# Gated token-mixing block, squared-ReLU MLP by seven-product multiplication, final normalisation

A Trainium2 kernel in raw Bass, and a series of changes to it. Each change is traced through the code, then its result is given.

The kernel handles four blocks of 512 tokens through normalisation, GELU, gated mixing and a residual, then 16 MLP cycles of seven products each, and a final normalisation. SP loads operands into four-slot rings; the scalar engine makes the high part of each split and the vector engine the low part; the tensor engine accumulates three passes in eight PSUM banks. The pool computes every `rstd` and, between those calls, runs 40 jobs through the one buffer `job`, which form sums of weight quarters (`wsum`) and of data quarters (second half of `xs`) in DRAM. It also stores `a2s` and loads the residual rows. Ordering between engines is by hand-counted semaphores, and each engine's stream is in program order, so a pool job that waits holds up every `rstd` and store behind it.

## The inputs

The reference program's inputs, by name, type and shape:

~~~text
x: float32 [1, 2048, 1024]
norm_mix_g: float32 [1, 1024]
norm_mlp_g: float32 [1, 1024]
final_g: float32 [1024]
a_w_in: float32 [1, 1024, 2048]
a_v_g: float32 [1, 1024]
a_w_s: float32 [1, 8, 128, 128]
a_b_s: float32 [1, 8, 128]
a_w_out: float32 [1, 1024, 1024]
b_w_in: float32 [0, 1024, 3072]
b_conv_w: float32 [0, 3, 1, 1024]
b_w_out: float32 [0, 1024, 1024]
c_w_in: float32 [0, 1024, 1024]
c_w_grp: float32 [0, 4, 256, 256]
c_scale: float32 [0, 1024]
d_w_in: float32 [0, 1024, 2760]
d_kv_g: float32 [0, 128]
d_w_uv: float32 [0, 16, 128, 64]
d_w_out: float32 [0, 1024, 1024]
mlp_w1: float32 [1, 1024, 4096]
mlp_w2: float32 [1, 4096, 1024]
~~~

## The kernel

This version passes the check below. Parts that the changes do not touch are left out, as marked.

~~~python
from contextlib import ExitStack
import concourse.bass as bass
from concourse import mybir
ALU = mybir.AluOpType
ACT = mybir.ActivationFunctionType
F32 = mybir.dt.float32
F32R = mybir.dt.float32r
BF16 = mybir.dt.bfloat16
P = 128
N = 512
EPS = 1e-6
SLOTS = 4
HI, LO = 0, 1
PASSES = ((HI, HI), (HI, LO), (LO, HI))
STEPS = 7
A11, A12, A21, A22, S2, S4, S3, S1 = range(8)
ACT_OPERAND = (A11, A12, S2, S1, S3, S4, A22)
B11, B12, B21, B22, T2, T1, T4, T3 = range(8)
WT_OPERAND = (B11, B21, T2, T1, T3, B22, T4)
def build(nc: bass.Bass, x, norm_mix_g, norm_mlp_g, final_g, a_w_in, a_v_g, a_w_s, a_b_s, a_w_out,
          mlp_w1, mlp_w2, out):
    _, L, D = x.shape
    F = mlp_w1.shape[2]
    G = a_w_s.shape[1]
    KD = D // P
    TT = N // P
    KU = 4
    BLOCKS = L // N
    PAIRS = BLOCKS // 2
    CHUNKS = F // (2 * N)
    assert D == 2 * N and G == KD == 8 and a_w_s.shape[2] == P and KU * P == N
    assert L == 4 * N and F == 4 * D
    UV, UU, UO, UNITS = 0, 4, 8, 12
    FIRST = BLOCKS * UNITS
    UP = PAIRS * CHUNKS
    CYCLES = 2 * UP
    LAST = CYCLES * STEPS
    x_v = x.rearrange("a (b t p) d -> (a b) p t d", t=TT, p=P)
    out_v = out.rearrange("a (b t p) d -> (a b) p t d", t=TT, p=P)
    w_in_v = a_w_in.rearrange("a (k p) f -> p (a k) f", p=P)
    w_out_v = a_w_out.rearrange("a (k p) f -> p (a k) f", p=P)
    w1_v = mlp_w1.rearrange("a (h k p) (c f) -> c p (a h) k f", p=P, k=KU, f=2 * N)
    w2_v = mlp_w2.rearrange("a (c h k p) f -> c p (a h) k f", p=P, k=KU, h=2)
    wsum = nc.dram_tensor("wsum", [2 * CHUNKS, P, 4, KU * N], F32, kind="Internal").ap()
    xs = nc.dram_tensor("xs", [PAIRS, P, 8, KU * N], F32, kind="Internal").ap()
    a2s = nc.dram_tensor("a2s", [UP, P, STEPS, KU * N], F32, kind="Internal").ap()
    x1s = nc.dram_tensor("x1s", [BLOCKS, P, TT, D], F32, kind="Internal").ap()
    ROW = 4 * D
    HALF = KD * N * 4
    at = [(nc.sbuf_base + 31) // 32 * 32]
    def region(nbytes):
        start = at[0]
        at[0] += nbytes
        return start
    def sb(name, shape, dt, offset):
        return nc.alloc_sbuf_tensor_at(name, shape, dt, offset=offset)
    UNIT = KU * N * 4
    ring = region(2 * SLOTS * UNIT)
    AB = [region(2 * HALF) for _ in range(2)]
    C1, C2, X1, R = (region(HALF) for _ in range(4))
    w_raw = [sb(f"w_raw{s}", [P, KU, N], F32, ring + 2 * s * UNIT) for s in range(SLOTS)]
    w_lo = [sb(f"w_lo{s}", [P, KU, N], F32R, ring + 2 * s * UNIT) for s in range(SLOTS)]
    w_hi = [sb(f"w_hi{s}", [P, KU, N], F32R, ring + (2 * s + 1) * UNIT) for s in range(SLOTS)]
    def pair(name, shape, start):
        return [sb(f"{name}_{n}", shape, F32R, start + i * HALF) for i, n in enumerate(("hi", "lo"))]
    hT = [pair(f"hT{r}", [P, KD, N], AB[r]) for r in range(2)]
    yT = [pair(f"yT{r}", [P, KD, N], AB[r]) for r in range(2)]
    vn = [pair(f"vn{r}", [P, TT, D], AB[1 - r]) for r in range(2)]
    x1T = [sb(f"x1T{q}", [P, KD, N], F32, AB[q % 2] if q < BLOCKS - 1 else R) for q in range(BLOCKS)]
    xin = sb("xin", [P, TT, D], F32, C1)
    vf = sb("vf", [P, TT, D], F32, C1)
    uT = sb("uT", [P, KD, N], F32, C2)
    x1n = sb("x1n", [P, TT, D], F32, C2)
    x1 = sb("x1", [P, TT, D], F32, X1)
    bias_rows = sb("bias_rows", [P, G, P], F32, R)
    wsT = [sb(f"wsT_{n}", [P, G, P], F32R, R + (1 + i) * 4 * G * P) for i, n in enumerate(("hi", "lo"))]
    biased = sb("biased", [P, 2, N], F32, R + 3 * 4 * G * P)
    ws_raw = sb("ws_raw", [P, G, P], F32, AB[1])
    gain_rows = sb("gain_rows", [3 * KD, P], F32, AB[1] + 4 * G * P)
    a_at = [AB[s // 2] + s % 2 * 2 * UNIT for s in range(SLOTS)]
    a_raw = [sb(f"a_raw{s}", [P, KU, N], F32, a_at[s]) for s in range(SLOTS)]
    a_lo = [sb(f"a_lo{s}", [P, KU, N], F32R, a_at[s]) for s in range(SLOTS)]
    a_hi = [sb(f"a_hi{s}", [P, KU, N], F32R, a_at[s] + UNIT) for s in range(SLOTS)]
    c11 = sb("c11", [P, KU, N], F32, C1)
    c12 = sb("c12", [P, KU, N], F32, C1 + UNIT)
    c22 = sb("c22", [P, KU, N], F32, X1)
    r21 = sb("r21", [P, KU, N], F32, X1 + UNIT)
    sums = [sb(f"sums{s}", [P, STEPS, N], F32, (C2, R)[s]) for s in range(2)]
    Y = [sb("Y0", [P, 2 * TT, D], F32, C1), sb("Y1", [P, 2 * TT, D], F32, X1)]
    job = sb("job", [P, 4, N], F32, region(4 * N * 4))
    final_g_rows = sb("final_g_rows", [P, D], F32, at[0] - 4 * N * 4)
    ident = sb("ident", [P, P], F32, region(4 * P))
    gains = sb("gains", [P, 3 * KD], F32, region(4 * 3 * KD))
    g_mix, g_mlp, g_v = (gains[:, i * KD:(i + 1) * KD] for i in range(3))
    junk = sb("junk", [P, D], BF16, region(2 * D))
    minus_half = sb("minus_half", [P, 2 * TT], F32, region(32))
    eps = sb("eps", [P, 2 * TT], F32, region(32))
    def stat(name):
        return sb(name, [P, 2 * TT], F32, region(32))
    x_sq, x_ms, x_rstd = stat("x_sq"), stat("x_ms"), stat("x_rstd")
    v_sq, v_ms, v_rstd = stat("v_sq"), stat("v_ms"), stat("v_rstd")
    x1_sq, x1_ms, x1_rstd = stat("x1_sq"), stat("x1_ms"), stat("x1_rstd")
    o_sq, o_ms, o_rstd = stat("o_sq"), stat("o_ms"), stat("o_rstd")
    assert at[0] <= nc.sbuf_usable_end, (at[0], nc.sbuf_usable_end)
    def f32(ap):
        return ap.bitcast(F32)
    with ExitStack() as ctx:
        BANK = [[ctx.enter_context(nc.psum_tensor(f"bank{s}{j}", [P, N], F32)) for j in range(4)]
                for s in range(2)]
        def sem(name):
            return ctx.enter_context(nc.semaphore(name))
        w_loaded = [sem(f"w_loaded{s}") for s in range(SLOTS)]
        w_hi_done, w_ready = sem("w_hi_done"), sem("w_ready")
        a_loaded = [sem(f"a_loaded{s}") for s in range(SLOTS)]
        a_hi_done, a_ready = sem("a_hi_done"), sem("a_ready")
        products = sem("products")
        mix_done, xT_done, x1T_done = sem("mix_done"), sem("xT_done"), sem("x1T_done")
        gains_loaded, ws_loaded = sem("gains_loaded"), sem("ws_loaded")
        bias_loaded, final_g_loaded = sem("bias_loaded"), sem("final_g_loaded")
        ident_zero, ident_done = sem("ident_zero"), sem("ident_done")
        half_done, ws_masked = sem("half_done"), sem("ws_masked")
        gains_T, gains_done = sem("gains_T"), sem("gains_done")
        ws_T, wsT_hi_done, wsT_done = sem("ws_T"), sem("wsT_hi_done"), sem("wsT_done")
        xin_loaded = [sem(f"xin_loaded{t}") for t in range(TT)]
        x1_loaded = sem("x1_loaded")
        squares = sem("squares")
        x_ms_done, x_rstd_done = sem("x_ms_done"), sem("x_rstd_done")
        xn_ready = sem("xn_ready")
        hT_hi_done, hT_ready = sem("hT_hi_done"), sem("hT_ready")
        v_gelu, u_gelu = sem("v_gelu"), sem("u_gelu")
        v_ms_done, v_rstd_done = sem("v_ms_done"), sem("v_rstd_done")
        v_hi_done, v_ready = sem("v_hi_done"), sem("v_ready")
        mix_read, y_done = sem("mix_read"), sem("y_done")
        y_hi_done, y_ready = sem("y_hi_done"), sem("y_ready")
        x1_attn, x1_stored = sem("x1_attn"), sem("x1_stored")
        x1_ms_done, x1_rstd_done = sem("x1_ms_done"), sem("x1_rstd_done")
        x1n_ready, x1T_copied, x1T_stored = sem("x1n_ready"), sem("x1T_copied"), sem("x1T_stored")
        job_loaded, job_step, job_stored = sem("job_loaded"), sem("job_step"), sem("job_stored")
        act_read, dve_read = sem("act_read"), sem("dve_read")
        first_half, second_half = sem("first_half"), sem("second_half")
        a2_stored = [sem(f"a2_stored{s}") for s in range(2)]
        Y_loaded = [sem(f"Y_loaded{h}") for h in range(2 * PAIRS)]
        o_ms_done, o_rstd_done = sem("o_ms_done"), sem("o_rstd_done")
        out_ready, early_stored, stored = sem("out_ready"), sem("early_stored"), sem("stored")
        def number(q, h):
            return q * UNITS + h
        def done(w, j=3):
            return 4 * w + j + 1
        def x_squares(q):
            return (3 * q - 1) * TT if q else 0
        def v_squares(q):
            return (3 * q + 1) * TT
        def x1_squares(q):
            return v_squares(q) + (2 if q < BLOCKS - 1 else 1) * TT
        def o_squares(b):
            return x1_squares(BLOCKS - 1) + TT + b * 2 * TT
        def banks_read(g, j, by_act):
            n = sum(4 for i in range(g) if read_by_act(i) == by_act)
            return n + j + 1
        def read_by_act(g):
            return g < UP * STEPS and g % STEPS in (0, 2, 3, 6)
        w1_jobs = [("w", c, k) for c in range(CHUNKS) for k in range(KU)]
        w2_jobs = [("w", CHUNKS + c, k) for c in range(CHUNKS) for k in range(KU)]
        s_jobs = [[("s", b, k) for k in range(KU)] for b in range(PAIRS)]
        jobs = w1_jobs[:15] + s_jobs[0] + w1_jobs[15:] + s_jobs[1] + w2_jobs
        def sums_stored(kind, index):
            return 16 * (jobs.index((kind, index, KU - 1)) + 1)
        block = ctx.enter_context(nc.Block())
        @block.sync
        def _(sp):
            def load_w(w, src):
                if w >= SLOTS:
                    sp.wait_ge(products, done(w - SLOTS))
                sp.dma_start(w_raw[w % SLOTS][:, :, :], src).then_inc(w_loaded[w % SLOTS], 16)
            def unit(q, h):
                half = slice((h % 2) * KU, (h % 2 + 1) * KU)
                if h < UO:
                    c = (D if h < UU else 0) + (h // 2 % 2) * N
                    load_w(number(q, h), w_in_v[:, half, c:c + N])
                else:
                    c = (h - UO) // 2 * N
                    load_w(number(q, h), w_out_v[:, half, c:c + N])
            def input_tiles(q):
                for t in range(TT):
                    sp.dma_start(xin[:, t, :], x_v[q][:, t, :]).then_inc(xin_loaded[t], 16)
            def weight_operand(g):
                n, i = g // STEPS, g % STEPS
                chunk = n % CHUNKS + (CHUNKS if n >= UP else 0)
                op = WT_OPERAND[i]
                if op < T2:
                    src = (w1_v[chunk] if n < UP else w2_v[chunk - CHUNKS])
                    src = src[:, op // 2, :, op % 2 * N:(op % 2 + 1) * N]
                else:
                    sp.wait_ge(job_stored, sums_stored("w", chunk))
                    src = wsum[chunk][:, op - T2, :].rearrange("p (k f) -> p k f", f=N)
                load_w(FIRST + g, src)
            def data_operand(g):
                n, i = g // STEPS, g % STEPS
                op = ACT_OPERAND[i]
                if g >= SLOTS:
                    sp.wait_ge(products, done(FIRST + g - SLOTS))
                elif g < 2:
                    sp.wait_ge(mix_done, BLOCKS * G)
                else:
                    sp.wait_ge(products, done(FIRST - 1))
                if n < UP:
                    b = n // CHUNKS
                    if op < S2:
                        sp.wait_ge(x1T_stored, 16 * 4 * (b + 1))
                    else:
                        sp.wait_ge(job_stored, sums_stored("s", b))
                    src = xs[b][:, op, :]
                else:
                    for s in range(2):
                        sp.wait_ge(a2_stored[s], 16 * 2 * (n - UP + 1))
                    src = a2s[n - UP][:, i, :]
                sp.dma_start(a_raw[g % SLOTS][:, :, :], src.rearrange("p (k f) -> p k f", f=N))\
                    .then_inc(a_loaded[g % SLOTS], 16)
            input_tiles(0)
            unit(0, 0)
            sp.dma_start(ws_raw[:, :, :], a_w_s.rearrange("a g t s -> t (a g) s")).then_inc(ws_loaded, 16)
            for h in range(1, SLOTS):
                unit(0, h)
            sp.dma_start(bias_rows[:, :, :], a_b_s.partition_broadcast(P).rearrange("p a g t -> p (a g) t"))\
                .then_inc(bias_loaded, 16)
            sp.dma_start(x1[:, :, :], x_v[0]).then_inc(x1_loaded, 16)
            for q in range(BLOCKS):
                for h in range(SLOTS, 9):
                    unit(q, h)
                if q < BLOCKS - 1:
                    sp.wait_ge(v_ready, q * TT + TT)
                    input_tiles(q + 1)
                for h in range(9, UNITS):
                    unit(q, h)
                if q < BLOCKS - 1:
                    for h in range(SLOTS):
                        unit(q + 1, h)
                else:
                    for g in range(2):
                        weight_operand(g)
                        data_operand(g)
                    weight_operand(2)
                sp.wait_ge(x1_attn, (q + 1) * 2 * TT)
                sp.dma_start(x1s[q], x1[:, :, :]).then_inc(x1_stored, 16)
                if q < BLOCKS - 1:
                    sp.wait_ge(x1_stored, 16 * (q + 1))
                    sp.wait_ge(x1n_ready, (q + 1) * TT)
                    sp.dma_start(x1[:, :, :], x_v[q + 1]).then_inc(x1_loaded, 16)
            data_operand(2)
            for g in range(3, LAST):
                weight_operand(g)
                data_operand(g)
            for t in range(2 * TT):
                sp.wait_ge(out_ready, 2 * TT + t + 1)
                sp.dma_start(out_v[2 + t // TT][:, t % TT, :], Y[1][:, t, :]).then_inc(stored, 16)
            sp.wait_ge(early_stored, 16 * 2 * TT)
            sp.wait_ge(stored, 16 * 2 * TT)
        @block.gpsimd
        def _(pool):
            pool.memset(ident[:, :], 0.0).then_inc(ident_zero, 1)
            pool.wait_ge(ident_zero, 1)
            pool.affine_select(out=ident[:, :], in_=ident[:, :], compare_op=ALU.not_equal, fill=1.0,
                               base=0, pattern=[[-1, P]], channel_multiplier=1).then_inc(ident_done, 1)
            pool.memset(minus_half[:, :], -0.5).then_inc(half_done, 1)
            pool.memset(eps[:, :], EPS).then_inc(half_done, 1)
            pool.wait_ge(half_done, 2)
            def rstd(sq, before, ms, ms_done, r, r_done, n, tiles=TT):
                for t in range(tiles):
                    pool.wait_ge(squares, before + t + 1)
                    pool.tensor_tensor(ms[:, t:t + 1], sq[:, t:t + 1], eps[:, t:t + 1], ALU.add)\
                        .then_inc(ms_done, 1)
                    pool.wait_ge(ms_done, n * tiles + t + 1)
                    pool.tensor_tensor(r[:, t:t + 1], ms[:, t:t + 1], minus_half[:, t:t + 1], ALU.pow)\
                        .then_inc(r_done, 1)
            def add_up(n):
                kind, index, k = jobs[n]
                if n:
                    pool.wait_ge(job_stored, 16 * n)
                if kind == "w":
                    src = (w1_v[index] if index < CHUNKS else w2_v[index - CHUNKS])[:, :, k, :]
                    pool.dma_start(job[:, :, :].rearrange("p (h f) n -> p h (f n)", h=2), src)\
                        .then_inc(job_loaded, 16)
                else:
                    pool.wait_ge(x1T_stored, 16 * 4 * (index + 1))
                    pool.dma_start(job[:, :, :], xs[index][:, 0:4, k * N:(k + 1) * N]).then_inc(job_loaded, 16)
                pool.wait_ge(job_loaded, 16 * (n + 1))
                q0, q1, q2, q3 = (job[:, i, :] for i in range(4))
                s = 4 * n
                if kind == "w":
                    pool.tensor_tensor(q3, q3, q1, ALU.subtract).then_inc(job_step, 1)
                    pool.wait_ge(job_step, s + 1)
                    pool.tensor_tensor(q1, q1, q0, ALU.subtract).then_inc(job_step, 1)
                    pool.wait_ge(job_step, s + 2)
                    pool.tensor_tensor(q0, q3, q0, ALU.add).then_inc(job_step, 1)
                    pool.wait_ge(job_step, s + 3)
                    pool.tensor_tensor(q2, q2, q0, ALU.subtract).then_inc(job_step, 1)
                else:
                    pool.tensor_tensor(q3, q2, q3, ALU.add).then_inc(job_step, 1)
                    pool.wait_ge(job_step, s + 1)
                    pool.tensor_tensor(q2, q0, q2, ALU.subtract).then_inc(job_step, 1)
                    pool.wait_ge(job_step, s + 2)
                    pool.tensor_tensor(q0, q3, q0, ALU.subtract).then_inc(job_step, 1)
                    pool.wait_ge(job_step, s + 3)
                    pool.tensor_tensor(q1, q1, q0, ALU.subtract).then_inc(job_step, 1)
                pool.wait_ge(job_step, s + 4)
                to = wsum[index][:, :, k * N:(k + 1) * N] if kind == "w" else xs[index][:, 4:8, k * N:(k + 1) * N]
                pool.dma_start(to, job[:, :, :]).then_inc(job_stored, 16)
            rstd(x_sq, x_squares(0), x_ms, x_ms_done, x_rstd, x_rstd_done, 0)
            pool.wait_ge(ws_loaded, 16)
            pool.affine_select(out=ws_raw[:, :, :], in_=ws_raw[:, :, :], compare_op=ALU.is_ge, fill=0.0,
                               base=0, pattern=[[0, G], [-1, P]], channel_multiplier=1)\
                .then_inc(ws_masked, 1)
            n = 0
            def next_jobs(count):
                nonlocal n
                for _ in range(count):
                    if n < len(jobs):
                        add_up(n)
                        n += 1
            for q in range(BLOCKS):
                next_jobs(2)
                rstd(v_sq, v_squares(q), v_ms, v_ms_done, v_rstd, v_rstd_done, q)
                next_jobs(1)
                if q < BLOCKS - 1:
                    rstd(x_sq, x_squares(q + 1), x_ms, x_ms_done, x_rstd, x_rstd_done, q + 1)
                next_jobs(2)
                rstd(x1_sq, x1_squares(q), x1_ms, x1_ms_done, x1_rstd, x1_rstd_done, q)
            for c in range(UP):
                next_jobs(3 if 2 <= c < 6 else 2)
                for j in range(KU):
                    pool.wait_ge(second_half, 6 * (KU * c + j + 1))
                    pool.wait_ge(first_half, 4 * (KU * c + j + 1))
                    pool.dma_start(a2s[c].rearrange("p i (k f) -> p i k f", f=N)[:, :, j, :],
                                   sums[j % 2][:, :, :]).then_inc(a2_stored[j % 2], 16)
            every = 16 * 2 * UP
            pool.dma_start(Y[0][:, 0:TT, :], x1s[0]).then_inc(Y_loaded[0], 16)
            pool.wait_ge(a2_stored[0], every)
            pool.dma_start(Y[0][:, TT:2 * TT, :], x1s[1]).then_inc(Y_loaded[1], 16)
            pool.dma_start(final_g_rows[:, :], final_g.partition_broadcast(P)).then_inc(final_g_loaded, 16)
            pool.dma_start(Y[1][:, 0:TT, :], x1s[2]).then_inc(Y_loaded[2], 16)
            pool.wait_ge(a2_stored[1], every)
            pool.dma_start(Y[1][:, TT:2 * TT, :], x1s[3]).then_inc(Y_loaded[3], 16)
            for b in range(PAIRS):
                rstd(o_sq, o_squares(b), o_ms, o_ms_done, o_rstd, o_rstd_done, b, 2 * TT)
                if b == 0:
                    for t in range(2 * TT):
                        pool.wait_ge(out_ready, t + 1)
                        pool.dma_start(out_v[t // TT][:, t % TT, :], Y[0][:, t, :]).then_inc(early_stored, 16)
        @block.scalar
        def _(act):
            def split_w(w):
                act.wait_ge(w_loaded[w % SLOTS], 16 * (w // SLOTS + 1))
                act.activation(w_hi[w % SLOTS][:, :, :], w_raw[w % SLOTS][:, :, :], ACT.Copy)\
                    .then_inc(w_hi_done, 1)
            def split_a(g):
                act.wait_ge(a_loaded[g % SLOTS], 16 * (g // SLOTS + 1))
                act.activation(a_hi[g % SLOTS][:, :, :], a_raw[g % SLOTS][:, :, :], ACT.Copy)\
                    .then_inc(a_hi_done, 1)
            def gelu_v(q, half):
                for t in range(TT):
                    act.wait_ge(products, done(number(q, UV + 2 * half + 1), t))
                    act.activation(vf[:, t, half * N:(half + 1) * N], BANK[half][t][:, :],
                                   ACT.Gelu_apprx_tanh).then_inc(v_gelu, 1)
            def gelu_u(q, half):
                for j in range(4):
                    act.wait_ge(products, done(number(q, UU + 2 * half + 1), j))
                    act.activation(uT[:, 4 * half + j, :], BANK[half][j][:, :],
                                   ACT.Gelu_apprx_tanh).then_inc(u_gelu, 1)
            def square(row, sq, t, n):
                if n:
                    act.wait_ge(squares, n)
                act.activation(junk[:, :], row, ACT.Square, scale=D ** -0.5,
                               accum_out=sq[:, t:t + 1]).then_inc(squares, 1)
            def split_v(q):
                if q > 0:
                    act.wait_ge(x1T_stored, 16 * 2 * q)
                for t in range(TT):
                    act.wait_ge(v_rstd_done, q * TT + t + 1)
                    act.activation(vn[q % 2][HI][:, t, :], vf[:, t, :], ACT.Copy, scale=v_rstd[:, t:t + 1])\
                        .then_inc(v_hi_done, 1)
            def split_y(q, g):
                act.wait_ge(y_done, q * G + g + 1)
                act.activation(yT[q % 2][HI][:, g, :], uT[:, g, :], ACT.Copy).then_inc(y_hi_done, 1)
            def split_h(q, half):
                for j in range(4):
                    k = 4 * half + j
                    act.wait_ge(xT_done, q * KD + k + 1)
                    act.activation(hT[q % 2][HI][:, k, :], BANK[1 - half][j][:, :], ACT.Copy,
                                   scale=g_mix[:, k:k + 1]).then_inc(hT_hi_done, 1)
            def keep_x1T(q, half):
                for j in range(4):
                    k = 4 * half + j
                    act.wait_ge(x1T_done, q * KD + k + 1)
                    s = 1 if q == BLOCKS - 1 else 1 - half
                    act.activation(x1T[q][:, k, :], BANK[s][j][:, :], ACT.Copy,
                                   scale=g_mlp[:, k:k + 1]).then_inc(x1T_copied, 1)
                act.wait_ge(x1T_copied, q * KD + 4 * half + 4)
                op = 2 * (q % 2) + half
                act.dma_start(xs[q // 2][:, op, :].rearrange("p (k f) -> p k f", f=N),
                              x1T[q][:, 4 * half:4 * half + 4, :]).then_inc(x1T_stored, 16)
            def block_act(q, last):
                w = number(q, 0)
                split_w(w + 2)
                split_w(w + 3)
                if q > 0:
                    keep_x1T(q - 1, 0)
                gelu_v(q, 0)
                split_w(w + 4)
                split_w(w + 5)
                if q > 0:
                    keep_x1T(q - 1, 1)
                gelu_v(q, 1)
                for t in range(TT):
                    act.wait_ge(v_gelu, q * 2 * TT + TT + t + 1)
                    square(vf[:, t, :], v_sq, t, v_squares(q) + t)
                split_w(w + 6)
                split_v(q)
                split_w(w + 7)
                gelu_u(q, 0)
                split_w(w + 8)
                if not last:
                    for t in range(TT):
                        act.wait_ge(xin_loaded[t], 16 * (q + 2))
                        square(xin[:, t, :], x_sq, t, x_squares(q + 1) + t)
                split_w(w + 9)
                gelu_u(q, 1)
                for g in range(G):
                    split_y(q, g)
                    if g == 3:
                        split_w(w + 10)
                if not last:
                    split_h(q + 1, 0)
                split_w(w + 11)
                split_w(w + 12)
                if not last:
                    split_h(q + 1, 1)
                else:
                    split_a(0)
                split_w(w + 13)
                for t in range(TT):
                    act.wait_ge(x1_attn, q * 2 * TT + TT + t + 1)
                    square(x1[:, t, :], x1_sq, t, x1_squares(q) + t)
            for i, g in enumerate((norm_mix_g, norm_mlp_g, a_v_g)):
                act.dma_start(gain_rows[i * KD:(i + 1) * KD, :],
                              g.rearrange("a (k p) -> (a k) p", p=P)).then_inc(gains_loaded, 16)
            for t in range(TT):
                act.wait_ge(xin_loaded[t], 16)
                square(xin[:, t, :], x_sq, t, t)
            split_h(0, 0)
            split_w(0)
            split_h(0, 1)
            split_w(1)
            for s in range(2):
                act.wait_ge(ws_T, 4 * s + 4)
                act.activation(wsT[HI][:, 4 * s:4 * s + 4, :], BANK[1][s][:, :], ACT.Copy)\
                    .then_inc(wsT_hi_done, 1)
            for q in range(BLOCKS):
                block_act(q, q == BLOCKS - 1)
            split_a(1)
            def keep_bank(g, j, to, func=ACT.Copy):
                act.wait_ge(products, done(FIRST + g, j))
                act.activation(to, BANK[g % 2][j][:, :], func).then_inc(act_read, 1)
            def finish_first(c, j):
                f = 4 * (KU * c + j)
                if KU * c + j >= 2:
                    act.wait_ge(a2_stored[j % 2], 16 * (2 * c + j // 2))
                elif j == 1:
                    act.wait_ge(x1T_stored, 16 * 2 * BLOCKS)
                act.wait_ge(dve_read, banks_read(c * STEPS + 5, j, False))
                act.activation(c11[:, j, :], c11[:, j, :], ACT.Relu).then_inc(first_half, 1)
                act.activation(c12[:, j, :], c12[:, j, :], ACT.Relu).then_inc(first_half, 1)
                act.wait_ge(first_half, f + 1)
                act.activation(sums[j % 2][:, 0, :], c11[:, j, :], ACT.Square).then_inc(first_half, 1)
                act.wait_ge(first_half, f + 2)
                act.activation(sums[j % 2][:, 1, :], c12[:, j, :], ACT.Square).then_inc(first_half, 1)
            def ahead(g, which):
                if g + 2 < LAST:
                    if which:
                        split_a(g + 2)
                    else:
                        split_w(FIRST + g + 2)
            def out_squares(b, h):
                g = (UP + (b + 1) * CHUNKS) * STEPS - 2 + h
                for j in range(TT):
                    act.wait_ge(dve_read, banks_read(g, j, False))
                    square(Y[b][:, h * TT + j, :], o_sq, h * TT + j, o_squares(b) + h * TT + j)
            for g in range(LAST):
                c, i = g // STEPS, g % STEPS
                up = c < UP
                ahead(g, 0)
                if g == 1:
                    keep_x1T(BLOCKS - 1, 0)
                if g == 3:
                    keep_x1T(BLOCKS - 1, 1)
                    act.wait_ge(x1_stored, 16 * BLOCKS)
                if i == 0 and 0 < c <= UP:
                    finish_first(c - 1, 2)
                    if up:
                        act.wait_ge(first_half, 4 * (KU * (c - 1) + 3))
                        keep_bank(g, 0, c11[:, 0, :])
                    ahead(g, 1)
                    finish_first(c - 1, 3)
                    if up:
                        act.wait_ge(first_half, 4 * KU * c)
                        for j in range(1, KU):
                            keep_bank(g, j, c11[:, j, :])
                elif up and i in (0, 2, 3):
                    to = {0: c11, 2: c12, 3: c22}[i]
                    if i == 3 and c:
                        act.wait_ge(second_half, 6 * KU * c)
                    keep_bank(g, 0, to[:, 0, :])
                    ahead(g, 1)
                    for j in range(1, KU):
                        keep_bank(g, j, to[:, j, :])
# ... lines 515 to 532 left out
            def split_w(w):
                s = w % SLOTS
                dve.wait_ge(w_hi_done, w + 1)
                dve.tensor_tensor(w_lo[s][:, :, :], w_raw[s][:, :, :], f32(w_hi[s][:, :, :]), ALU.subtract)\
                    .then_inc(w_ready, 1)
            def split_a(g):
                s = g % SLOTS
                dve.wait_ge(a_hi_done, g + 1)
                dve.tensor_tensor(a_lo[s][:, :, :], a_raw[s][:, :, :], f32(a_hi[s][:, :, :]), ALU.subtract)\
                    .then_inc(a_ready, 1)
            def split_h(q, half):
                for j in range(4):
                    k = 4 * half + j
                    dve.wait_ge(hT_hi_done, q * KD + k + 1)
                    dve.scalar_tensor_tensor(out=hT[q % 2][LO][:, k, :], in0=BANK[1 - half][j][:, :],
                                             scalar=g_mix[:, k:k + 1], in1=f32(hT[q % 2][HI][:, k, :]),
                                             op0=ALU.mult, op1=ALU.subtract).then_inc(hT_ready, 1)
            def norm_rows(to, rows, r, r_done, q, ready):
                for t in range(TT):
                    dve.wait_ge(r_done, q * TT + t + 1)
                    dve.tensor_scalar(to[:, t, :], rows[:, t, :], r[:, t:t + 1], None, ALU.mult)\
                        .then_inc(ready, 1)
            def split_v(q):
                for t in range(TT):
                    dve.wait_ge(v_hi_done, q * TT + t + 1)
                    dve.scalar_tensor_tensor(out=vn[q % 2][LO][:, t, :], in0=vf[:, t, :],
                                             scalar=v_rstd[:, t:t + 1], in1=f32(vn[q % 2][HI][:, t, :]),
                                             op0=ALU.mult, op1=ALU.subtract).then_inc(v_ready, 1)
            def gate(q, g):
                dve.wait_ge(mix_done, q * G + g + 1)
                dve.scalar_tensor_tensor(
                    out=biased[:, g % 2, :].rearrange("p (n t) -> p n t", t=P),
                    in0=BANK[g // 4][g % 4][:, :].rearrange("p (n t) -> p n t", t=P),
                    scalar=g_v[:, g:g + 1], in1=bias_rows[:, g:g + 1, :].to_broadcast([P, TT, P]),
                    op0=ALU.mult, op1=ALU.add).then_inc(mix_read, 1)
                dve.wait_ge(mix_read, q * G + g + 1)
                dve.tensor_tensor(uT[:, g, :], uT[:, g, :], biased[:, g % 2, :], ALU.mult)\
                    .then_inc(y_done, 1)
            def split_y(q, g):
                dve.wait_ge(y_hi_done, q * G + g + 1)
                dve.tensor_tensor(yT[q % 2][LO][:, g, :], uT[:, g, :], f32(yT[q % 2][HI][:, g, :]),
                                  ALU.subtract).then_inc(y_ready, 1)
            def add_attention(q, half):
                for t in range(TT):
                    dve.wait_ge(products, done(number(q, UO + 2 * half + 1), t))
                    rows = x1[:, t, half * N:(half + 1) * N]
                    dve.tensor_tensor(rows, BANK[half][t][:, :], rows, ALU.add).then_inc(x1_attn, 1)
# ... lines 580 to 633 left out
            def add_bank(g, j, rows):
                dve.wait_ge(products, done(FIRST + g, j))
                dve.tensor_tensor(rows, BANK[g % 2][j][:, :], rows, ALU.add).then_inc(dve_read, 1)
# ... lines 637 to 654 left out
            def ahead(g, which):
                if g + 2 < LAST:
                    if which:
                        split_a(g + 2)
                    else:
                        split_w(FIRST + g + 2)
            def scale_out(b, t):
                dve.wait_ge(o_rstd_done, b * 2 * TT + t + 1)
                dve.scalar_tensor_tensor(out=Y[b][:, t, :], in0=Y[b][:, t, :], scalar=o_rstd[:, t:t + 1],
                                         in1=final_g_rows[:, :], op0=ALU.mult, op1=ALU.mult)\
                    .then_inc(out_ready, 1)
# ... lines 666 to 726 left out
            def token_major(operand, w, s, a, between=None, ready=None):
                unit(w, s, a == 0, a == 1,
                     lambda part, k, j: operand[part][:, a * KU + k, j * P:(j + 1) * P],
                     lambda part, k, j: (w_hi, w_lo)[part][w % SLOTS][:, k, :], between, ready)
            def feature_major(operand, w, s, a, between=None):
                unit(w, s, a == 0, a == 1,
                     lambda part, k, j: (w_hi, w_lo)[part][w % SLOTS][:, k, j * P:(j + 1) * P],
                     lambda part, k, j: operand[part][:, a * KU + k, :], between)
            def transposes(rows, half, s, signal, ready=None):
                for t in range(TT):
                    if ready:
                        ready(t)
                    for j in range(4):
                        k = 4 * half + j
                        ins = pe.transpose(BANK[s][j][:, t * P:(t + 1) * P],
                                           rows[:, t, k * P:(k + 1) * P], ident[:, :])
                        if t == TT - 1:
                            ins.then_inc(signal, 1)
            def mix(q):
                pe.wait_ge(v_ready, q * TT + TT)
                pe.wait_ge(u_gelu, q * G + 4)
                for g in range(G):
                    if g >= 4:
                        pe.wait_ge(u_gelu, q * G + g + 1)
                    for t in range(TT):
                        for n, (x_part, y_part) in enumerate(PASSES):
                            ins = pe.matmul(BANK[g // 4][g % 4][:, t * P:(t + 1) * P],
                                            vn[q % 2][x_part][:, t, g * P:(g + 1) * P],
                                            wsT[y_part][:, g, :], start=n == 0, stop=n == 2)
                    ins.then_inc(mix_done, 1)
            def block_pe(q, last):
                w = number(q, 0)
                def x1T_half(half):
                    if half == 0:
                        pe.wait_ge(x1n_ready, q * TT)
                    else:
                        pe.wait_ge(v_gelu, q * 2 * TT + TT)
                    transposes(x1n, half, 1 - half, x1T_done)
                def xT_half(half):
                    if half == 0:
                        pe.wait_ge(mix_read, q * G + G)
                    else:
                        pe.wait_ge(x1_attn, q * 2 * TT + TT)
                    transposes(xin, half, 1 - half, xT_done,
                               lambda t: pe.wait_ge(xn_ready, (q + 1) * TT + t + 1))
# ... lines 772 to 812 left out
            def bank_free(g, j):
                if g >= 2:
                    by_act = read_by_act(g - 2)
                    pe.wait_ge(act_read if by_act else dve_read, banks_read(g - 2, j, by_act))
                elif g == 0:
                    pe.wait_ge(x1_attn, BLOCKS * 2 * TT - TT)
                if g in (1, 3):
                    pe.wait_ge(x1T_copied, (BLOCKS - 1) * KD + (4 if g == 3 else 0) + j + 1)
# ... lines 821 to 841 left out
_INS = ["x", "norm_mix_g", "norm_mlp_g", "final_g", "a_w_in", "a_v_g", "a_w_s", "a_b_s", "a_w_out",
        "mlp_w1", "mlp_w2"]
def kernel(**inputs):
# ... lines 845 to 849 left out
    for name in _INS:
        a = np.ascontiguousarray(inputs[name])
        arrays[f"in_{name}"] = a
        args.append(nc.dram_tensor(f"in_{name}", a.shape, mybir.dt.from_np(a.dtype),
                                   kind="ExternalInput").ap())
    out = nc.dram_tensor("out", inputs["x"].shape, F32, kind="ExternalOutput").ap()
# ... lines 856 to 859 left out
~~~

## The check

Each version is built for the chip and then run in the instruction-level simulator with its race detector on. The run must end, and the outputs must be finite and agree with the reference within bounds. A version can fail by a data race (a PSUM bank conflict among them), a semaphore race, a deadlock, NaN or inf, wrong values, a read of memory that it has not written, or a refusal by the build. The simulator fills memory that was never written with NaN and refuses most reads of bytes that still belong to an earlier tile.

## Change 1, to the kernel above

~~~diff
--- before.py
+++ after.py
@@ -162,7 +162,7 @@
         w1_jobs = [("w", c, k) for c in range(CHUNKS) for k in range(KU)]
         w2_jobs = [("w", CHUNKS + c, k) for c in range(CHUNKS) for k in range(KU)]
         s_jobs = [[("s", b, k) for k in range(KU)] for b in range(PAIRS)]
-        jobs = w1_jobs[:15] + s_jobs[0] + w1_jobs[15:] + s_jobs[1] + w2_jobs
+        jobs = w1_jobs + w2_jobs[:1] + s_jobs[0] + w2_jobs[1:8] + s_jobs[1] + w2_jobs[8:]
         def sums_stored(kind, index):
             return 16 * (jobs.index((kind, index, KU - 1)) + 1)
         block = ctx.enter_context(nc.Block())
@@ -318,7 +318,7 @@
                         add_up(n)
                         n += 1
             for q in range(BLOCKS):
-                next_jobs(2)
+                next_jobs(3)
                 rstd(v_sq, v_squares(q), v_ms, v_ms_done, v_rstd, v_rstd_done, q)
                 next_jobs(1)
                 if q < BLOCKS - 1:
@@ -326,7 +326,7 @@
                 next_jobs(2)
                 rstd(x1_sq, x1_squares(q), x1_ms, x1_ms_done, x1_rstd, x1_rstd_done, q)
             for c in range(UP):
-                next_jobs(3 if 2 <= c < 6 else 2)
+                next_jobs(2)
                 for j in range(KU):
                     pool.wait_ge(second_half, 6 * (KU * c + j + 1))
                     pool.wait_ge(first_half, 4 * (KU * c + j + 1))
~~~

The change moves `s_jobs` later in `jobs`, interleaving them with `w2_jobs`, and has the pool run six jobs per block and two per cycle. Two things are to be checked: whether each `s_jobs` entry waits on an `x1T_stored` count reachable without `rstd` calls that the pool issues later, and whether `job_stored` reaches each `sums_stored` value before work the pool itself awaits needs it.

Each block now runs 3 + 1 + 2 entries. `s_jobs[0]` stands at 17 to 20. Entry 17, the last of block 2, needs `x1T_stored` at 64, four `keep_x1T` stores. Block 2's `rstd(v_sq, ...)` has by then awaited `squares` up to 32, and the scalar engine issues those after `keep_x1T(1, 1)`, so all four stores are issued. `s_jobs[1]`, at 28 to 31, runs in cycles 2 and 3 and needs 128. Cycle 1's `first_half` wait for 32 is met at g = 14, after `keep_x1T(BLOCKS - 1, 1)` at g = 3. No later `rstd` takes part.

`sums_stored("s", 0)` is 336, from entry 20 at the start of block 3; SP asks in `data_operand(2)`, after its block loop. `sums_stored("s", 1)` is 512, asked at g = 30. Entry 31 precedes cycle 3's waits, and cycle 2's halves are awaited by `act` at g = 24, where `ahead` reaches only operand 26. The calls total 24 + 16 = 40. The sums of `w1_jobs`, entries 0 to 15, come from blocks 0 to 2, and SP first asks for them after loading block 3's last unit. Sums of `w2_jobs` are first asked at g = 58, while entry 39 follows cycle 6, whose halves are awaited at g = 52.

Verdict: it passes the check.

Result: the version passed the check.

## Change 2, to the kernel above

~~~diff
--- before.py
+++ after.py
@@ -326,7 +326,7 @@
                 next_jobs(2)
                 rstd(x1_sq, x1_squares(q), x1_ms, x1_ms_done, x1_rstd, x1_rstd_done, q)
             for c in range(UP):
-                next_jobs(3 if 2 <= c < 6 else 2)
+                next_jobs(2)
                 for j in range(KU):
                     pool.wait_ge(second_half, 6 * (KU * c + j + 1))
                     pool.wait_ge(first_half, 4 * (KU * c + j + 1))
~~~

The change makes the pool run two jobs in every cycle of the `UP` loop, where four cycles ran three. Two things are to be checked: whether the `next_jobs` calls together cover every entry of `jobs`, so that `job_stored` reaches each value `weight_operand` awaits, and whether the last store from `job` has finished reading before `final_g_rows` overwrites that memory.

Each block calls for 2, 1 and 2 entries, so four blocks run 20, and eight cycles now run 16. `jobs` has 40 entries; the last four, 36 to 39, are `w2_jobs[12:]`, the sums of chunk 7. `job_stored` therefore ends at 16 * 36 = 576. `weight_operand(79)`, with n = 11 and i = 2, awaits `sums_stored("w", 7)`, which is 640. The entries are not covered, and that count has no source.

Entry 35's store, the last, is issued in cycle 7 ahead of that cycle's `a2s` stores on the same Pool queue. `final_g_rows` is loaded after `a2_stored[0]` reaches `every`, 256, and a DMA engine's semaphore write lands only after its earlier writes. This place holds.

SP stops before `load_w(FIRST + g, src)` for g = 79. The scalar engine stops in `ahead(77, 0)`, whose `split_w(127)` needs that load. `out_squares(0, 0)` belongs to g = 82, so `squares` stays at 48. The pool, with no `next_jobs` left, awaits 49 in its output `rstd`. SP waits for the pool, the pool for the scalar engine, and that engine for SP: deadlock.

Verdict: it deadlocks.

Result: the version deadlocked.

~~~text
DeadlockException: Deadlock detected!
simulate(): machine quiescent with 30 timeline(s) still parked — deadlock:
  core 0 I-13272: parked on SemWait { wait: SyncWait { sync_type: semaphore, id: 105, ant_name: Some("w_ready"), wait_mode: sem_ge_imm, wait_value: Some(128), wait_reg: None }, receive_overhead_ns: 12 }
  core 0 I-1706: parked on SemWait { wait: SyncWait { sync_type: semaphore, id: 134, ant_name: Some("squares"), wait_mode: sem_ge_imm, wait_value: Some(49), wait_reg: None }, receive_overhead_ns: 35 }
  core 0 I-1708: parked on DeviceAcquire { device: Engine { engine: Pool, component: WAIT_STAGE }, role: OTHER, parts: DeviceParts { mask: 65535, mode: 0 } }
  core 0 I-1710: parked on DeviceAcquire { device: Engine { engine: Pool, component: WAIT_STAGE }, role: OTHER, parts: DeviceParts { mask: 65535, mode: 0 } }
[cut]
~~~

## Change 3, on top of change 1

~~~diff
--- before.py
+++ after.py
@@ -162,7 +162,7 @@
         w1_jobs = [("w", c, k) for c in range(CHUNKS) for k in range(KU)]
         w2_jobs = [("w", CHUNKS + c, k) for c in range(CHUNKS) for k in range(KU)]
         s_jobs = [[("s", b, k) for k in range(KU)] for b in range(PAIRS)]
-        jobs = w1_jobs + w2_jobs[:1] + s_jobs[0] + w2_jobs[1:8] + s_jobs[1] + w2_jobs[8:]
+        jobs = w1_jobs + w2_jobs[:2] + s_jobs[0] + w2_jobs[2:4] + s_jobs[1] + w2_jobs[4:]
         def sums_stored(kind, index):
             return 16 * (jobs.index((kind, index, KU - 1)) + 1)
         block = ctx.enter_context(nc.Block())
@@ -326,7 +326,7 @@
                 next_jobs(2)
                 rstd(x1_sq, x1_squares(q), x1_ms, x1_ms_done, x1_rstd, x1_rstd_done, q)
             for c in range(UP):
-                next_jobs(2)
+                next_jobs(3 if 2 <= c < 6 else 2)
                 for j in range(KU):
                     pool.wait_ge(second_half, 6 * (KU * c + j + 1))
                     pool.wait_ge(first_half, 4 * (KU * c + j + 1))
~~~

The change moves `s_jobs[1]` four places earlier in `jobs` and `s_jobs[0]` one later, and runs three jobs in cycles two to five. Two things are to be checked: whether `x1T_stored` can reach the count `s_jobs[1]` awaits without the pool's later `a2s` stores, and whether `job_stored` reaches the `sums_stored` value for `s_jobs[0]` without work the pool issues after it.

`s_jobs[1]` now stands at 24 to 27, and four blocks run entries 0 to 23, so cycles 0 and 1 run it ahead of their own `a2s` stores. It awaits `x1T_stored` at 128, whose last two stores are `keep_x1T(BLOCKS - 1, 0)` at g = 1 and `keep_x1T(BLOCKS - 1, 1)` at g = 3. Their rows need the `rstd(x1_sq, ...)` of q = 3, issued at the end of block 3. `finish_first` first awaits `a2_stored` for c = 0 and j = 2, at g = 7, and `data_operand` awaits `a2_stored` only for n of 8 and up. The count is reached without those stores.

`s_jobs[0]` stands at 18 to 21, so `sums_stored("s", 0)` is 352. Entry 21 is block 3's `next_jobs(1)`. Its `x1T_stored` wait is 64, from stores the scalar engine issues in `block_act(1)` and `block_act(2)`. SP awaits 352 in `data_operand(2)`, after its block loop, so nothing behind entry 21 is needed.

`sums_stored("s", 1)` is 448, asked at g = 30; entry 27 follows only cycle 0's halves, awaited by `act` at g = 10. The calls offer 24 + 20, enough for 40.

Verdict: it passes the check.

Result: the version passed the check.

## Change 4, to the kernel above

~~~diff
--- before.py
+++ after.py
@@ -318,7 +318,7 @@
                         add_up(n)
                         n += 1
             for q in range(BLOCKS):
-                next_jobs(2)
+                next_jobs(3)
                 rstd(v_sq, v_squares(q), v_ms, v_ms_done, v_rstd, v_rstd_done, q)
                 next_jobs(1)
                 if q < BLOCKS - 1:
@@ -326,7 +326,7 @@
                 next_jobs(2)
                 rstd(x1_sq, x1_squares(q), x1_ms, x1_ms_done, x1_rstd, x1_rstd_done, q)
             for c in range(UP):
-                next_jobs(3 if 2 <= c < 6 else 2)
+                next_jobs(2)
                 for j in range(KU):
                     pool.wait_ge(second_half, 6 * (KU * c + j + 1))
                     pool.wait_ge(first_half, 4 * (KU * c + j + 1))
~~~

The change has the pool run three jobs instead of two at the start of each block and two in every later cycle, leaving the order of `jobs` alone. Two things are to be checked: whether the `x1T_stored` count awaited by each `s_jobs` entry can be reached before the `rstd` calls queued behind it, and whether the `next_jobs` calls still cover all of `jobs`.

In `jobs`, `s_jobs[0]` stands at 15 to 18 and `s_jobs[1]` at 20 to 23. Each block now runs 3 + 1 + 2 = 6 entries. Entries 15 to 18 need `x1T_stored` at 64; entry 15 comes in block 2 after its `rstd(v_sq, ...)`, whose squares the scalar engine issues after `keep_x1T(1, 1)`, so that count is met. Block 3 opens with `next_jobs(3)`, entries 18, 19 and 20. Entry 20 awaits `16 * 4 * (index + 1)` = 128 in front of `rstd(v_sq, v_squares(q), ...)` for q = 3.

Eight `keep_x1T` stores make 128. Those of q = 0 to 2 give 96, the last two of them in `block_act(3)` ahead of its `split_v`. The two of q = 3 are issued at g = 1 and g = 3, after `block_act(3)`. Inside it `split_v(3)` awaits `v_rstd_done` at 13, while the pool has raised it to 12 and holds the next `rstd` behind entry 20. The pool waits for the scalar engine and the scalar engine for the pool.

The calls do cover `jobs`: 24 + 16 = 40. The run still deadlocks, with `x1T_stored` at 96.

Verdict: it deadlocks.

Result: the version deadlocked.

~~~text
DeadlockException: Deadlock detected!
simulate(): machine quiescent with 59 timeline(s) still parked — deadlock:
  core 0 I-1376: parked on SemWait { wait: SyncWait { sync_type: semaphore, id: 156, ant_name: Some("x1T_stored"), wait_mode: sem_ge_imm, wait_value: Some(128), wait_reg: None }, receive_overhead_ns: 8 }
  core 0 I-2371: parked on SemWait { wait: SyncWait { sync_type: semaphore, id: 143, ant_name: Some("v_rstd_done"), wait_mode: sem_ge_imm, wait_value: Some(13), wait_reg: None }, receive_overhead_ns: 8 }
  core 0 I-2373: parked on DeviceAcquire { device: Engine { engine: Activation, component: WAIT_STAGE }, role: OTHER, parts: DeviceParts { mask: 65535, mode: 0 } }
  core 0 I-2375: parked on DeviceAcquire { device: Engine { engine: Activation, component: WAIT_STAGE }, role: OTHER, parts: DeviceParts { mask: 65535, mode: 0 } }
[cut]
~~~
